# A change to a kernel

A Trainium2 kernel in Tile. Each change is traced through the code before it is run; then its result is given, and at the end why.

## The inputs

From the reference program:

~~~python
D_MODEL = 1024
BATCH = 1
SEQ = 1024
DEPTH = 1
CHUNK = 64
N_META = 16
EPS = 1e-6
POOL_GROUPS = 4
POOL_WINDOWS = (2, 4, 8, 16)
POOL_WIDTH = D_MODEL // 4
POOL_GDIM = POOL_WIDTH // POOL_GROUPS
CONV_WIDTH = D_MODEL // 4
CONV_KSIZE = 31
FOX_HEADS = 8
FOX_HEAD_DIM = 64
FOX_WIDTH = FOX_HEADS * FOX_HEAD_DIM
Q_BLOCK = 128
N_BRANCH = 3
IN_SPLITS = (POOL_WIDTH, CONV_WIDTH, CONV_WIDTH, FOX_WIDTH, FOX_WIDTH, FOX_WIDTH, FOX_HEADS, N_BRANCH * D_MODEL)
N_IN = sum(IN_SPLITS)
N_GROUPS = 4
EXPERTS_PER_GROUP = 4
N_EXPERTS = N_GROUPS * EXPERTS_PER_GROUP
TOP_K = 2
EXPERT_HIDDEN = D_MODEL // 4
MAX_STREAM_OFFSET = 4096
D_RNN = D_MODEL
LRU_BLOCK_W = 256
LRU_BLOCKS = D_RNN // LRU_BLOCK_W
CONV_W = 4
LRU_C = 8.0
MLA_HEADS = 16
V_HEAD = D_MODEL // MLA_HEADS
QK_NOPE = 64
QK_ROPE = 32
QK_HEAD = QK_NOPE + QK_ROPE
Q_LORA = 768
KV_LORA = 256
ROPE_THETA = 10000.0
N_BRANCH_2 = 2
IN_SPLITS_2 = (D_RNN, D_RNN, Q_LORA, KV_LORA, QK_ROPE, N_BRANCH_2 * D_MODEL)
def setup_inputs(seed=0):
    out = dict(first_inputs(seed))
    for name, value in second_inputs(seed + 1).items():
        if name != "x":
            out[name + "_2"] = value
    return out
def setup_inputs(seed=0):
    import zlib
    import numpy as np
    out = dict(_drawn_inputs(seed))
    spreads = {}
    factors = {'router_g_b': 3.791,
     'router_e_b': 6.258,
     'lru_ba_2': 54.642,
     'lru_bx_2': 33.655,
     'q_a_g_2': 4.033,
     'kv_a_g_2': 3.708,
     'q_norm_g_2': 4.871,
     'k_norm_g_2': 4.809,
     'router_group_b_2': 17.303,
     'router_expert_b_2': 13.926}
    for name, (base, spread) in spreads.items():
        noise = np.random.default_rng([zlib.crc32(name.encode()), seed]).standard_normal(out[name].shape)
        drawn = base * np.exp(spread * noise) if base else spread * noise
        out[name] = __import__('jax').numpy.asarray(drawn.astype(out[name].dtype))
    for name, factor in factors.items():
        out[name] = (out[name] * factor).astype(out[name].dtype)
    return out
~~~

## The kernel

This version passes the check below. Parts that the changes do not touch are left out, as marked.

~~~python
from contextlib import ExitStack
import numpy as np
import concourse.bass as bass
import concourse.tile as tile
from concourse import mybir
from concourse._compat import with_exitstack
F32 = mybir.dt.float32
F32R = mybir.dt.float32r
BF = mybir.dt.bfloat16
I32 = mybir.dt.int32
AF = mybir.ActivationFunctionType
OP = mybir.AluOpType
# ... lines 13 to 16 left out
D = 1024
# ... lines 18 to 21 left out
EPS = 1e-6
MLS, MLD, MLR = 3, 8, 18
class Side:
# ... lines 25 to 27 left out
    def add(self, tag, gen, after=-1):
        self.q.append((tag, gen, after))
    def step(self):
        tag, gen, _ = self.q[0]
        try:
            v = next(gen)
# ... lines 34 to 37 left out
        except StopIteration:
            self.q.pop(0)
# ... lines 40 to 80 left out
class Kern:
    def __init__(self, ctx, tc, A, out, dbg=None):
        self.ctx, self.tc, self.A, self.out, self.dbg_out = ctx, tc, A, out, dbg or {}
        nc = self.nc = tc.nc
        self.te, self.ve, self.ac, self.gp, self.sy = nc.tensor, nc.vector, nc.scalar, nc.gpsimd, nc.sync
        ent = ctx.enter_context
        self.cst = ent(tc.tile_pool(name="cst", bufs=1))
        self.slab = ent(tc.tile_pool(name="slab", bufs=1))
# ... lines 89 to 93 left out
        self.LD, self.LS = 3, 1
# ... lines 95 to 97 left out
        return self.slab.tile([128, SLOT], dt, name="s4", tag="s4", bufs=41)
    def h(self, dt=F32):
        return self.slab.tile([128, 512], dt, name="s2", tag="s2", bufs=8)
# ... lines 101 to 105 left out
    def s(self, n, dt=F32, tag="sm", bufs=12):
        return self.slab.tile([128, n], dt, name=f"{tag}{n}", tag=f"{tag}{n}", bufs=bufs)
# ... lines 108 to 114 left out
    def w_emit(self, i):
        loads, n, pool = self.wq[i]
        st = self.t()
        for dst, src in loads:
            if callable(src):
                src(dst(st))
            else:
                self.sy.dma_start(dst(st), src)
        self.wstage[i] = st
    def w_split(self, i):
        loads, n, pool = self.wq[i]
        st = self.wstage.pop(i)
        hi, lo = self.t(F32R), self.t(F32R)
        self.ac.activation(hi[:, :n], st[:, :n], AF.Copy)
# ... lines 129 to 133 left out
    def w_ahead(self):
        while self.wdma < min(len(self.wq), self.wi + self.LD + 1):
            self.w_emit(self.wdma)
            self.wdma += 1
        while self.wspl < min(self.wdma, self.wi + self.LS + 1):
            self.w_split(self.wspl)
            self.wspl += 1
    def w(self):
        self.w_ahead()
        r = self.wready.pop(self.wi)
        self.wi += 1
        return r
    def split(self, src, hi, lo):
        self.ac.activation(hi, src, AF.Copy)
# ... lines 148 to 151 left out
        ve, gp, A = self.ve, self.gp, self.A
# ... lines 153 to 175 left out
        gp.iota(self.io, pattern=[[1, 192]], base=0, channel_multiplier=0, allow_small_or_imprecise_dtypes=True)
        self.pcol = self.c([128, 1])
        gp.iota(self.pcol, pattern=[[1, 1]], base=0, channel_multiplier=1, allow_small_or_imprecise_dtypes=True)
        self.tid = self.c([128, 16])
        gp.iota(self.tid, pattern=[[0, 2], [1, 8]], base=0, channel_multiplier=0,
                allow_small_or_imprecise_dtypes=True)
# ... lines 182 to 206 left out
    def rstd_a(self, ss, n, width, rows=128):
        v, q = self.s(width)[:rows], self.s(width)[:rows]
        self.ve.tensor_scalar(v, ss, 1.0 / n, EPS, op0=OP.mult, op1=OP.add)
        self.ac.activation(q, v, AF.Sqrt)
        return v, q
    def rstd_b(self, v, q):
        ve = self.ve
        r = self.s(q.shape[-1])[:q.shape[0]]
        ve.reciprocal(r, q)
# ... lines 216 to 220 left out
    def rstd(self, ss, n, width, rows=128):
        return self.rstd_b(*self.rstd_a(ss, n, width, rows))
    def sumsq(self, x, ss, n=D):
        j = self.t()
        self.ac.activation(j[:x.shape[0], :n], x, AF.Square, accum_out=ss)
    def to_T(self, xs, half, g):
        for k in range(8):
# ... lines 228 to 231 left out
            self.ac.activation(self.uh[k][:, sl], ps, AF.Copy, scale=g[:, k:k + 1])
# ... lines 233 to 260 left out
    def attn_max(self, H, half):
# ... lines 262 to 264 left out
        for ii in range(4):
# ... lines 266 to 272 left out
            for j, (c0, c1, s0) in enumerate(ch):
# ... lines 274 to 280 left out
                self.ve.tensor_reduce(mx[:, ii, j:j + 1], ps[:, c0 - s0:c1 - s0], axis=AX.X, op=OP.max)
# ... lines 282 to 284 left out
        self.ve.tensor_reduce(m, mx, axis=AX.X, op=OP.max)
# ... lines 286 to 289 left out
        self.ac.activation(m8, ps[:4, :128], AF.Copy, scale=-1.0)
# ... lines 291 to 293 left out
    def attn_stream(self, units, side, lag=2):
        pend, later = [], []
        def pv(it):
            H, U, half, j, rows, c, pf, first, last = it
            if first:
                U["pv"] = self.p()
            o = U["pv"]
            self.mm(o[:66, c:], H["v"](j)[:rows], pf[:rows, c:], first, last and not c)
            if last:
# ... lines 303 to 305 left out
                f = H["done"](half, U.pop("pv"))
                if f:
                    later.append([8, f])
        for u, (tag, geth, half) in enumerate(units):
            side.unit = u
            side.ensure(tag)
            H = geth()
# ... lines 313 to 315 left out
            U = {}
            for n, j in enumerate(order):
# ... lines 318 to 337 left out
                while len(pend) > lag:
                    pv(pend.pop(0))
                for x in later:
                    x[0] -= 1
                while later and later[0][0] <= 0:
                    later.pop(0)[1]()
        while pend:
            pv(pend.pop(0))
        for x in later:
            x[1]()
    def attn_evac(self, y, hh, half, pv, rl):
        self.ac.activation(y[hh * 64:hh * 64 + 64, half * 512:half * 512 + 512], pv[:64, :], AF.Copy)
        r = 32 * (2 * hh + half)
        self.ac.activation(rl[r:r + 1, :], pv[64:65, :], AF.Copy)
# ... lines 352 to 357 left out
    def plan_one(self):
        A = self.A
# ... lines 360 to 394 left out
    def u_one(self):
        A = self.A
        self.uh = [self.t(F32R) for _ in range(8)]
        self.ul = [self.t(F32R) for _ in range(8)]
# ... lines 399 to 401 left out
        for half in range(2):
            xs = []
            ss = self.s(4)
            for i in range(4):
                xt = self.t()
                r0 = (half * 4 + i) * 128
                self.sy.dma_start(xt[:, :D], x[r0:r0 + 128, :])
                xs.append(xt)
                self.sumsq(xt[:, :D], ss[:, i:i + 1])
            r = self.rstd(ss, D, 4)
# ... lines 412 to 415 left out
        self.sy.dma_start(mt[:NM, :D], A["meta"])
        ss = self.s(4)
        self.sumsq(mt[:NM, :D], ss[:NM, 0:1])
        r = self.rstd(ss[:NM, 0:1], D, 1, NM)
# ... lines 420 to 423 left out
        for k in range(8):
            pk = ps[:, k * NM:(k + 1) * NM]
            self.ac.activation(self.uh[k][:, 0:NM], pk, AF.Copy, scale=g[:, k:k + 1])
            self.ve.scalar_tensor_tensor(self.ul[k][:, 0:NM], pk, g[:, k:k + 1], self.uh[k][:, 0:NM],
                                         op0=OP.mult, op1=OP.subtract)
    def v_one(self):
        A, ve, ac = self.A, self.ve, self.ac
        V = self.V = [self.t() for _ in range(5)]
# ... lines 432 to 434 left out
        for grp in range(2):
            W = [self.w() for _ in range(2)]
            nc_, a = (264, 8) if grp == 0 else (256, 0)
            for b in range(9):
# ... lines 439 to 451 left out
                ac.activation(hv[:, :, 0:64], pv, AF.Copy)
# ... lines 453 to 458 left out
    def forget(self, fg):
        ve, ac = self.ve, self.ac
# ... lines 461 to 465 left out
        ve.tensor_tensor(w, w, x, op=OP.min)
        ac.activation(w, w, AF.Exp)
        self.log1p(w, u, l, z)
        ve.tensor_scalar(z, x, 0.0, None, op0=OP.min)
# ... lines 470 to 472 left out
        for b in range(9):
# ... lines 474 to 477 left out
            ac.activation(fr[:8, c0:c0 + rows], ps[:8, :rows], AF.Copy, scale=-1.0)
        F = self.t()
        on = self.t()
        ve.memset(on[:8, :1040], 1.0)
        ve.tensor_tensor_scan(F[:8, :1040], on[:8, :1040], fr[:8, :1040], 0.0, op0=OP.mult, op1=OP.add)
        Fh, Fl = self.t(F32R), self.t(F32R)
        self.split(F[:8, :1040], Fh[:8, :1040], Fl[:8, :1040])
# ... lines 485 to 487 left out
    def log1p(self, w, u, l, z):
        ve = self.ve
        ve.tensor_scalar(u, w, 1.0, None, op0=OP.add)
        self.ac.activation(l, u, AF.Ln)
        ve.tensor_scalar(u, u, -1.0, None, op0=OP.add)
        ve.tensor_scalar(z, u, 0.0, None, op0=OP.is_equal)
        ve.tensor_add(u, u, z)
        ve.reciprocal(u, u)
# ... lines 496 to 499 left out
    def kq_one(self):
        ac = self.ac
        r = []
        for meta in (True, False):
# ... lines 504 to 506 left out
            for ps, n in ((pm, NM), (pa, 512), (pb, 512)):
                if ps is not None:
                    ac.activation(t[:, c0:c0 + n], ps[:, :n], AF.Copy)
# ... lines 510 to 512 left out
    def sets(self, r0, r1):
        st = [self.t(F32R) for _ in range(4)]
# ... lines 515 to 517 left out
    def sums(self):
        self.MX = [[self.slab.tile([128, 4, 3], F32, name="mx", tag="mx", bufs=4) for _ in range(2)]
                   for _ in range(2)]
# ... lines 521 to 526 left out
    def prep_one(self, KQ, SE, h, half, Hs):
        ac, ve = self.ac, self.ve
        k, q = KQ[h // 2]
        rs = slice((h % 2) * 64, (h % 2) * 64 + 64)
        if half == 0:
            qA, qB, kA, kB = SE[h % 2]
            H = Hs[h] = dict(n=h, qA=qA, qS=qB, kA=kA, kS=kB, KM=66, KF=67, sh=NM, mQ=self.mQ1, mT=self.mT1,
# ... lines 534 to 539 left out
        H = Hs[h]
        if half and h % 2:
            KQ.pop(h // 2)
        a, b = ((0, 528), (528, 1040))[half]
        ac.activation(H["kA"][0:64, a:b], k[rs, a:b], AF.Copy)
# ... lines 545 to 548 left out
        ac.activation(H["qA"][0:64, a:b], q[rs, a:b], AF.Copy, scale=0.125)
# ... lines 550 to 552 left out
        ac.activation(H["qS"][64:128, a:b], q[rs, a:b], AF.Copy, scale=0.125)
        yield 400
    def make_ys(self):
        self.ys = {}
        z = self.t()
        self.ve.memset(z, 0.0)
        for lay in self.lays:
            ys = self.ys[lay.E] = self.d([lay.RB + lay.MS * 128, D], F32, f"ys{lay.E}")
            for b in range(lay.MS):
                if b % 3 == 0:
                    yield
                self.sy.dma_start(ys[lay.RB + b * 128:lay.RB + (b + 1) * 128, :], z[:, :D])
    def attn_one(self):
        self.ycs = self.d([4, 128, T], F32, "ycs")
        Hs, Y = {}, {}
        def done(half, pv, h):
# ... lines 569 to 573 left out
            if hh and half:
                Y.pop(pr)
                rr = self.h()
                self.ve.reciprocal(rr, rl)
# ... lines 578 to 585 left out
        for pr in range(4):
            if pr == 2:
                self.LD, self.LS = 1, 0
                SE[0] = self.sets(64, 67)
                for half in range(2):
                    for _ in prep(0, half):
                        pass
            if pr == 3:
                for half in range(2):
                    for _ in self.attn_max(Hs[0], half):
                        pass
# ... lines 597 to 600 left out
    def attn_units(self, heads, prep, Hs, done):
        side = Side(0.5)
        def mx(h, half):
            yield from self.attn_max(Hs[h], half)
        units = []
        for n, h in enumerate(heads):
            def geth(h=h, end=n == len(heads) - 1):
                H = Hs[h]
                if end:
                    self.LD, self.LS = 3, 1
# ... lines 611 to 623 left out
    def conv_pool_in(self):
        A, ac, ve = self.A, self.ac, self.ve
        cw = self.cw = self.c([128, 2, 31])
        for c in range(2):
            self.gp.dma_start(cw[:, c, :], A["conv_w"][0][:, c * 128:(c + 1) * 128].rearrange("k p -> p k"))
        self.cgl, self.cpl = [], []
        for c in range(2):
# ... lines 631 to 634 left out
            for ps, c0, n in ((vm, 14, NM), (va, 30, 512), (vb, 542, 512)):
                ac.activation(tv[:, c0:c0 + n], ps[:, :n], AF.Copy)
# ... lines 637 to 649 left out
        for c in range(2):
            pa, pb, pm = self.projT(self.w(), True)
            a = self.t()
            for ps, c0, n in ((pm, 0, NM), (pa, NM, 512), (pb, NM + 512, 512)):
                ac.activation(a[:, c0:c0 + n], ps[:, :n], AF.Copy)
            self.cpl.append(a)
    def conv_one(self):
        A, ac, ve, cw = self.A, self.ac, self.ve, self.cw
        cb, lg, lb = (self.col(A[n][0], 2) for n in ("conv_b", "conv_ln_g", "conv_ln_b"))
        y = []
        for c in range(2):
            gl, a = self.cgl[c], self.t()
            ve.tensor_scalar(a[:, :T], gl[:, 0:T], cw[:, c, 0:1], cb[:, c:c + 1], op0=OP.mult, op1=OP.add)
            yield 700
            for k in range(1, 31):
                ve.scalar_tensor_tensor(a[:, :T], gl[:, k:k + T], cw[:, c, k:k + 1], a[:, :T],
# ... lines 666 to 669 left out
        for half in range(2):
# ... lines 671 to 683 left out
            ve.tensor_scalar(v, ps, EPS, None, op0=OP.add)
            ac.activation(r, v, AF.Sqrt)
            ve.reciprocal(r, r)
# ... lines 687 to 706 left out
        A, ac, ve = self.A, self.ac, self.ve
# ... lines 708 to 745 left out
    def merge_one(self):
        ac, ve = self.ac, self.ve
# ... lines 748 to 754 left out
        def branch(W, o, ys, nk, g, first, m):
            pa, pb = self.ytile(W, o, ys, nk)
            for ps, half in ((pa, 0), (pb, 1)):
                sl = slice(half * 512, half * 512 + 512)
                if first:
# ... lines 760 to 763 left out
        def gate():
            pa, pb, _ = self.projT(self.w())
# ... lines 766 to 772 left out
        for m in range(8):
            next(zero, None)
            next(zero, None)
# ... lines 776 to 780 left out
        for _ in zero:
            pass
# ... lines 783 to 794 left out
    def ytile(self, W, o, ys, nk):
        wh, wl = W
        pa, pb = self.p(), self.p()
        for k in range(nk):
            ks = slice(o + k * 128, o + k * 128 + 128)
            for w, j in ((wh, 0), (wh, 1), (wl, 0)):
                f, e = k == 0 and w is wh and j == 0, k == nk - 1 and w is wl
                self.mm(pa, w[:, ks], ys[k][j][:, 0:512], f, e)
                self.mm(pb, w[:, ks], ys[k][j][:, 512:1024], f, e)
# ... lines 804 to 806 left out
    def mix_out(self, resid, g_ffn, wr_g, wr_e, br_g, br_e, lay, tag):
        ac, ve, te = self.ac, self.ve, self.te
# ... lines 809 to 822 left out
        self.hk = []
        def load(half):
            st = []
            for c in range(4):
                t = self.t()
                for j in range(2):
                    self.sy.dma_start(t[:, j * 512:j * 512 + 512], self.ms[2 * c + j][:, half * 512:half * 512 + 512])
# ... lines 830 to 835 left out
        def router(i, h, r):
            vT = self.t()
            for q in range(2):
# ... lines 839 to 842 left out
                ac.activation(vT[:, q * 512:(q + 1) * 512], ps, AF.Copy)
# ... lines 844 to 847 left out
        def row(i):
            h = self.t()
            self.sy.dma_start(h[:, :D], resid[i * 128:i * 128 + 128, :])
            self.hk.append(h)
# ... lines 852 to 855 left out
        for i in range(8):
# ... lines 857 to 862 left out
            h = self.hk[i]
# ... lines 864 to 889 left out
            if i > 5:
                next(ch, None)
            ve.tensor_add(h[:, 0:512], h[:, 0:512], p0)
            ve.tensor_add(h[:, 512:1024], h[:, 512:1024], p1)
            ss = self.s(1)
            self.sumsq(h[:, :D], ss)
            r = self.rstd(ss, D, 1)
# ... lines 897 to 902 left out
            if i == 5:
                ch = self.choose(L, lay, 0, 4, R_)
                next(ch)
            if i == 7:
                ch = self.choose(L, lay, 4, 7, R_)
                next(ch)
        self.LS, self.LD = 0, 6 * lay.NP - 1
        self.w_ahead()
        router(*pend)
        next(ch)
        c7 = self.choose(L, lay, 7, 8, R_)
        next(c7)
        next(ch, None)
        next(c7)
        next(c7, None)
        ch = c7 = None
        return vs, self.route(L, lay, R_, tag)
    def choose(self, L, lay, t0, t1, R):
        ac, ve, te = self.ac, self.ve, self.te
# ... lines 922 to 924 left out
        arena, at = self.t(), [0]
# ... lines 926 to 936 left out
        def red(x, op, o=None):
            o = mk() if o is None else o
            ve.tensor_reduce(o, x, axis=AX.X, op=op)
            return o
        def first(x, m, k, oh):
            io = self.io[:, None, :k].to_broadcast([128, n, k])
            e = mk(k)
            ve.tensor_tensor(e, x, bc(m, k), op=OP.is_equal)
            ve.scalar_tensor_tensor(e, io, float(-k), e, op0=OP.add, op1=OP.mult)
            i = red(e, OP.min)
            ve.scalar_tensor_tensor(oh, io, float(-k), bc(i, k), op0=OP.add, op1=OP.is_equal)
            return oh
        ts = slice(t0, t1)
        gl = L[:, ts, 0:4]
        ohg = first(gl, red(gl, OP.max, R["gm"][:, ts]), 4, mk(4))
# ... lines 952 to 955 left out
        ohs = [first(es, red(es, OP.max, R["m1"][:, ts]), EG, mk(EG))]
        ve.scalar_tensor_tensor(es, ohs[0], NEG, es, op0=OP.mult, op1=OP.add)
        ohs.append(first(es, red(es, OP.max, R["m2"][:, ts]), EG, mk(EG)))
        for k in range(2):
            ve.tensor_tensor(R["A"][:, k, ts, :].rearrange("p t (g j) -> p t g j", g=4),
                             ohg[:, :, :, None].to_broadcast([128, n, 4, EG]),
                             ohs[k][:, :, None, :].to_broadcast([128, n, 4, EG]), op=OP.mult)
        ve.tensor_tensor(R["Ab"][:, ts, :], R["A"][:, 0, ts, :], R["A"][:, 1, ts, :], op=OP.add)
        for t in range(t0, t1):
            ve.tensor_tensor(R["S"][:, t + 1, :], R["S"][:, t, :], R["Ab"][:, t, :], op=OP.add)
        if t1 == 8:
            ve.tensor_copy(R["S"][:, 9, :], R["S"][:, 8, :])
        yield
        cum = self.p()
        te.matmul(cum[:, :n * E], self.onesb, R["S"][:, ts, :].rearrange("p t e -> p (t e)"), start=True, stop=False)
        te.matmul(cum[:, :n * E], self.upper, R["Ab"][:, ts, :].rearrange("p t e -> p (t e)"), start=False, stop=True)
        bt = self.slab.tile([128, 2 * SLOT], BF, name="s4", tag="s4", bufs=41)
        C2 = bt[:, :4 * n * E].rearrange("p (k t c e) -> p k t c e", k=2, t=n, c=2)
        R1 = bt[:, 4 * n * E:4 * n * E + 2 * n * W].rearrange("p (k t r) -> p k t r", k=2, t=n)
        for k in range(2):
# ... lines 976 to 979 left out
            ac.activation(C2[:, k, :, 0, :], Ak, AF.Copy, scale=self.pcol[:, 0:1])
        for k in range(2):
            ve.tensor_tensor(C2[:, k, :, 1, :], R["A"][:, k, ts, :], bc(self.tid[:, ts], E), op=OP.mult)
# ... lines 983 to 989 left out
    def route_new(self, lay):
        E, sm, ve, gp = lay.E, self.slab, self.ve, self.gp
# ... lines 992 to 1002 left out
        R["S"] = bt[:, 8 * E:18 * E].rearrange("p (t e) -> p t e", e=E)
        R["ec"] = bt[:, 18 * E:18 * E + 1]
        gp.memset(R["S"][:, 0, :], 0.0)
        gp.tensor_scalar(up, self.pcol, float(E), None, op0=OP.is_ge)
        gp.tensor_scalar(R["wc"], up, 127.0, 1.0, op0=OP.mult, op1=OP.add)
        gp.tensor_scalar(pm, up, float(-E), None, op0=OP.mult)
        gp.tensor_tensor(pm, pm, self.pcol, op=OP.add)
# ... lines 1010 to 1027 left out
    def route(self, L, lay, R, tag):
        ve, te = self.ve, self.te
# ... lines 1030 to 1037 left out
        te.matmul(tr[:E2, 0:E], self.onesb[:, :E2], R["S"][:, 8, :], start=True, stop=True)
        te.matmul(tr[:E2, E:E + 2], R["S"][:, 8:10, :].rearrange("p t e -> p (t e)"), self.onesb[:, 0:2],
# ... lines 1040 to 1043 left out
        ve.tensor_scalar(cmp, kr, kc, None, op0=OP.is_gt)
        ve.tensor_reduce(pos, cmp, axis=AX.X, op=OP.add)
# ... lines 1046 to 1058 left out
    def route_rest(self, L, lay, R, tag, r, tr, ar, bt):
        ac, ve, te, gp = self.ac, self.ve, self.te, self.gp
        E, MS, RB = lay.E, lay.MS, lay.RB
# ... lines 1062 to 1073 left out
        for t, c in ((R["cap"], cap), (R["base"], base)):
            ve.tensor_tensor(tmp, perm, t[:E], op=OP.mult)
            ve.tensor_reduce(c, tmp, axis=AX.X, op=OP.add)
        ve.tensor_sub(nov, n, cap)
        ve.tensor_scalar(nov, nov, 0.0, 127.0, op0=OP.max, op1=OP.add)
# ... lines 1079 to 1081 left out
        for _ in range(4):
# ... lines 1083 to 1089 left out
        for _ in range(4):
# ... lines 1091 to 1095 left out
        at = self.t()
# ... lines 1097 to 1105 left out
        tok = [mk(16) for _ in range(3)]
        Af = R["A"].rearrange("p k t e -> p (k t) e")
        for j in range(3):
            big = self.t()[:, :16 * E].rearrange("p (a e) -> p a e", e=E)
            ve.tensor_tensor(big, Af, tab[:, j, None, :].to_broadcast([128, 16, E]), op=OP.mult)
            ve.tensor_reduce(tok[j], big, axis=AX.X, op=OP.add)
# ... lines 1112 to 1116 left out
        ve.tensor_tensor(cap, rk, cap, op=OP.is_ge)
# ... lines 1118 to 1120 left out
        slot = sm.tile([128, 16], I32, name="slot", tag="slot", bufs=1)
# ... lines 1122 to 1133 left out
        ac.activation(C2[:, :, 0, :], C1, AF.Copy, scale=self.pcol[:, 0:1])
# ... lines 1135 to 1137 left out
        R1 = self.slab.tile([128, 2 * SLOT], BF, name="s4", tag="s4", bufs=41)[:, :2048]
# ... lines 1139 to 1143 left out
        for _ in range(4):
# ... lines 1145 to 1156 left out
        cw = sm.tile([128, 16], F32, name="cw", tag="cw", bufs=1)
# ... lines 1158 to 1161 left out
        ve.tensor_reduce(pg, dg, axis=AX.X, op=OP.add)
        ve.reciprocal(pg, pg)
        ve.tensor_sub(d, R["m2"], R["m1"])
        ac.activation(d, d, AF.Exp)
        ve.tensor_scalar(q, d, 1.0, None, op0=OP.add)
        ve.reciprocal(q, q)
        ve.tensor_mul(cw[:, 0:8], pg, q)
        ve.tensor_mul(cw[:, 8:16], cw[:, 0:8], d)
# ... lines 1170 to 1174 left out
        ve.tensor_reduce(ei, cmp, axis=AX.X, op=OP.add)
# ... lines 1176 to 1178 left out
        ve.tensor_scalar(p4, self.pcol, 4.0, None, op0=OP.mult)
# ... lines 1180 to 1186 left out
        r.update(slot=slot, nr=nr, lix=lix, cw=cw, wi=wi)
    def plan_moe(self, w1, w3, w2, lay, box):
# ... lines 1189 to 1193 left out
        def src(a, p, k):
            if p < lay.NP:
                return a[p, k]
            def go(dst):
# ... lines 1198 to 1201 left out
                self.sy.dma_start(dst, a[bass.ds(val[p], 1), k].rearrange("o p f -> (o p) f"))
# ... lines 1203 to 1207 left out
                self.w_add([(al, src(a2, p, k2))], 1024, k2 == 1)
    def moe(self, r, vs):
        ac, ve, te, gp = self.ac, self.ve, self.te, self.gp
        lay = r["lay"]
        ys = self.ys[lay.E]
        X, Hn, HT, XG, WK = {}, {}, {}, {}, {}
        def gather(b):
            XG[b] = []
            for j, (s, n) in enumerate(lay.units(b)):
                x = self.t()
                gp.indirect_dma_start(out=x[:n, :D], out_offset=None, in_=vs,
                                      in_offset=bass.IndirectOffsetOnAxis(ap=r["idx"][:n, j, b:b + 1], axis=0))
                XG[b].append((x[:n], self.idn[:n, :n], s, n))
        def xT(b):
            X[b] = []
            for x, idn, s, n in XG.pop(b):
                xh, xl = self.t(F32R), self.t(F32R)
                m = 512 // n
                for q in range(0, 8, m):
                    ps, w = self.p(), min(m, 8 - q) * n
                    for k in range(q, min(q + m, 8)):
                        te.transpose(ps[:, (k - q) * n:(k - q + 1) * n], x[:, k * 128:(k + 1) * 128], idn)
                    sl = slice(q * n, q * n + w)
                    ac.activation(xh[:, sl], ps[:, :w], AF.Copy)
                    ve.tensor_sub(xl[:, sl], ps[:, :w], xh[:, sl])
                X[b].append((xh, xl, s, n))
        def up(b):
            U = X.pop(b)
            P = [self.p() for _ in U]
            for kk in range(4):
                wh, wl = self.w()
                next(gen, None)
                for k in range(2):
                    for ps, (xh, xl, s, n) in zip(P, U):
                        ks = slice((2 * kk + k) * n, (2 * kk + k + 1) * n)
                        for x, w in ((xh, wh), (xh, wl), (xl, wh)):
                            rhs = w[:, :1024].rearrange("p (w k h) -> p w k h", w=2, k=2)[:, :, k, :]
                            te.matmul(ps[:n].rearrange("p (w h) -> p w h", w=2), x[:, ks], rhs,
                                      start=kk == 0 and k == 0 and x is xh and w is wh,
                                      stop=kk == 3 and k == 1 and x is xl)
            Hn[b] = []
            for ps, (_, _, s, n) in zip(P, U):
                h = self.h()
                ac.activation(h[:n, 0:256], ps[:n, 0:256], AF.Silu)
                ve.tensor_mul(h[:n, 256:512], h[:n, 0:256], ps[:n, 256:512])
                Hn[b].append((h, s, n))
        def hT(b):
            HT[b] = []
            for h, s, n in Hn.pop(b):
                ps = self.p()
                for k in range(2):
                    te.transpose(ps[:, k * n:(k + 1) * n], h[:n, 256 + k * 128:256 + (k + 1) * 128], self.idn[:n, :n])
                t = self.h(F32R)
                ac.activation(t[:, 0:2 * n], ps[:, 0:2 * n], AF.Copy)
                ve.tensor_sub(t[:, 256:256 + 2 * n], ps[:, 0:2 * n], t[:, 0:2 * n])
                HT[b].append((t, s, n))
        def down(b):
            W = WK.pop(b)
            for t, s, n in HT.pop(b):
                p0, p1 = self.p(), self.p()
                for k in range(2):
                    wh, wl = W[k]
                    hh, hl = t[:, k * n:k * n + n], t[:, 256 + k * n:256 + k * n + n]
                    for a, w in ((hh, wh), (hh, wl), (hl, wh)):
                        f, e = k == 0 and a is hh and w is wh, k == 1 and a is hl
                        self.mm(p0[:n], a, w[:, 0:512], f, e)
                        self.mm(p1[:n], a, w[:, 512:1024], f, e)
                y = self.t()
                ac.activation(y[:n, 0:512], p0[:n], AF.Copy)
                ac.activation(y[:n, 512:1024], p1[:n], AF.Copy)
                gp.dma_start(ys[s:s + n, :], y[:n, :D])
        O = lay.order
        gen = r.pop("gen")
        gather(O[0])
        gather(O[1])
        xT(O[0])
        for i, b in enumerate(O):
            if i + 2 < len(O):
                gather(O[i + 2])
            if i + 1 < len(O):
# ... lines 1288 to 1293 stand in the diff
                down(O[i - 1])
        hT(O[-1])
        down(O[-1])
        return ys
    def moe_rest(self, r, vs, ys, w1, w3, w2):
        ac, ve, te, gp = self.ac, self.ve, self.te, self.gp
        lay = r["lay"]
        g1 = w1.rearrange("e (p kk k) h -> (e p kk) (k h)", kk=4, k=2)
        g3 = w3.rearrange("e (p kk k) h -> (e p kk) (k h)", kk=4, k=2)
        g2 = w2.rearrange("e r d -> (e r) d")
        def gather(dst, src, ix):
            gp.indirect_dma_start(out=dst, out_offset=None, in_=src,
                                  in_offset=bass.IndirectOffsetOnAxis(ap=ix, axis=0))
        n = self.nc.values_load(r["nr"][0:1, 0:1], min_val=0, max_val=lay.MS)
        with self.tc.For_i(0, n, 1) as i:
            ix, wx = self.s(1, I32, tag="lx", bufs=1), self.s(6, I32, tag="lw", bufs=1)
            ve.tensor_copy(ix, r["lix"][:, bass.ds(i, 1)])
            ve.tensor_copy(wx, r["wi"][:, bass.ds(i, 1), :].rearrange("p o c -> p (o c)"))
            x = self.t()
            gather(x[:, :D], vs, ix[:, 0:1])
            xh, xl = self.t(F32R), self.t(F32R)
            for q in range(2):
                ps = self.p()
                for k in range(4):
                    kk = 4 * q + k
                    te.transpose(ps[:, k * 128:(k + 1) * 128], x[:, kk * 128:(kk + 1) * 128], self.idn)
                self.split(ps, xh[:, q * 512:q * 512 + 512], xl[:, q * 512:q * 512 + 512])
            ps = self.p()
            for kk in range(4):
                st, wh, wl = self.t(), self.t(F32R), self.t(F32R)
                gather(st[:, 0:512], g1, wx[:, kk:kk + 1])
                gather(st[:, 512:1024], g3, wx[:, kk:kk + 1])
                self.split(st[:, :D], wh[:, :D], wl[:, :D])
                for k in range(2):
                    ks = slice((2 * kk + k) * 128, (2 * kk + k) * 128 + 128)
                    for a, w in ((xh, wh), (xh, wl), (xl, wh)):
                        te.matmul(ps.rearrange("p (w h) -> p w h", w=2), a[:, ks],
                                  w[:, :1024].rearrange("p (w k h) -> p w k h", w=2, k=2)[:, :, k, :],
                                  start=kk == 0 and k == 0 and a is xh and w is wh,
                                  stop=kk == 3 and k == 1 and a is xl)
            h = self.h()
            ac.activation(h[:, 0:256], ps[:, 0:256], AF.Silu)
            ve.tensor_mul(h[:, 256:512], h[:, 0:256], ps[:, 256:512])
            ps = self.p()
            for k in range(2):
                te.transpose(ps[:, k * 128:(k + 1) * 128], h[:, 256 + k * 128:256 + (k + 1) * 128], self.idn)
            t = self.h(F32R)
            self.split(ps[:, 0:256], t[:, 0:256], t[:, 256:512])
            p0, p1 = self.p(), self.p()
            for k in range(2):
                st, wh, wl = self.t(), self.t(F32R), self.t(F32R)
                gather(st[:, :D], g2, wx[:, 4 + k:5 + k])
                self.split(st[:, :D], wh[:, :D], wl[:, :D])
                hh, hl = t[:, k * 128:k * 128 + 128], t[:, 256 + k * 128:256 + k * 128 + 128]
                for a, w in ((hh, wh), (hh, wl), (hl, wh)):
                    f, e = k == 0 and a is hh and w is wh, k == 1 and a is hl
                    self.mm(p0, a, w[:, 0:512], f, e)
                    self.mm(p1, a, w[:, 512:1024], f, e)
            y = self.t()
            ac.activation(y[:, 0:512], p0, AF.Copy)
            ve.tensor_copy(y[:, 512:1024], p1)
            self.sy.dma_start(ys[bass.ds(i * 128 + lay.RB, 128), :], y[:, :D])
    def fetch(self, i, r, ys):
        t = []
        for k in range(2):
            y = self.t()
            self.gp.indirect_dma_start(out=y[:, :D], out_offset=None, in_=ys,
                                       in_offset=bass.IndirectOffsetOnAxis(
                                           ap=r["slot"][:, 8 * k + i:8 * k + i + 1], axis=0))
            t.append(y)
        return t
    def combine(self, i, r, t):
        h = self.hk[i]
        for k in range(2):
            self.ve.scalar_tensor_tensor(h[:, :D], t[k][:, :D], r["cw"][:, 8 * k + i:8 * k + i + 1], h[:, :D],
                                         op0=OP.mult, op1=OP.add)
        return h
    def plan_two(self):
        A = self.A
        wk = A["w_in_2"][0].rearrange("(k p) c -> p k c", p=128)
        def colt(c0):
            self.w_add([(lambda t: t[:, :1024].rearrange("p (k c) -> p k c", k=8), wk[:, :, c0:c0 + 128])], 1024)
        wa = A["lru_wa_2"][0].rearrange("b (i p) j -> b p i j", p=128)
        wx = A["lru_wx_2"][0].rearrange("b (i p) j -> b p i j", p=128)
        for hb in range(4):
            for base in (0, 1024):
                for c in (2 * hb, 2 * hb + 1):
                    colt(base + c * 128)
            self.w_add([(lambda t: t[:, 0:512].rearrange("p (i j) -> p i j", i=2), wa[hb]),
                        (lambda t: t[:, 512:1024].rearrange("p (i j) -> p i j", i=2), wx[hb])], 1024)
            for base in (4128, 3104):
                for c in (2 * hb, 2 * hb + 1):
                    colt(base + c * 128)
        for c in range(6):
            colt(2048 + c * 128)
        for k0, nk in ((0, 3), (3, 3), (6, 2)):
            self.w_add([(lambda t, nk=nk: t[:, :288 * nk].rearrange("p (k c) -> p k c", k=nk),
                         wk[:, k0:k0 + nk, 2816:3104])], 288 * nk)
        wq = A["w_uq_2"][0].rearrange("(k p) c -> p k c", p=128)
        wv = A["w_ukv_2"][0].rearrange("(k p) c -> p k c", p=128)
        for g in range(4):
            for j in range(3):
                self.w_add([(lambda t: t[:, :768].rearrange("p (k c) -> p k c", k=2),
                             wq[:, 2 * j:2 * j + 2, g * 384:(g + 1) * 384])], 768)
        for g in range(4):
            self.w_add([(lambda t: t[:, :1024].rearrange("p (k c) -> p k c", k=2),
                         wv[:, :, g * 512:(g + 1) * 512])], 1024)
# ... lines 1401 to 1407 stand in the diff
        self.x2 = self.d([T, D], F32, "x2")
# ... lines 1409 to 1466 stand in the diff
        A, ac, ve = self.A, self.ac, self.ve
        cw = self.c([128, 8, 4])
        for k in range(4):
            self.gp.dma_start(cw[:, :, k], A["conv_w_2"][0][k].rearrange("(c p) -> p c", p=128))
        cb, ba, bx, lam = (self.col(A[n][0], 8) for n in ("conv_b_2", "lru_ba_2", "lru_bx_2", "lru_lambda_2"))
        w, u, l, z = (self.s(8, tag="la", bufs=4) for _ in range(4))
        ve.tensor_scalar(w, lam, -1.0, None, op0=OP.mult)
        ve.tensor_tensor(w, w, lam, op=OP.min)
        ac.activation(w, w, AF.Exp)
        self.log1p(w, u, l, z)
        ve.tensor_scalar(z, lam, -1.0, 0.0, op0=OP.mult, op1=OP.max)
        ve.tensor_add(l, l, z)
        sp = self.c([128, 8])
        ve.tensor_scalar(sp, l, -4.0, None, op0=OP.mult)
        self.yas = self.d([8, 128, T], F32, "yas")
        self.g1s = self.d([8, 128, T], F32, "g1s")
        side = Side(0.7, 4000.0)
        def rec(c, r, x, g, gr):
            th, om, sq = self.t(), self.t(), self.t()
            ac.activation(th[:, :T], r[:, :T], AF.Tanh, scale=sp[:, c:c + 1])
            ve.tensor_scalar(om[:, :T], th[:, :T], -1.0, 1.0, op0=OP.mult, op1=OP.add)
            ac.activation(sq[:, :T], th[:, :T], AF.Sqrt, scale=-1.0)
            yield 700
            for half in range(2):
                sl = slice(half * 512, half * 512 + 512)
                ve.reciprocal(om[:, sl], om[:, sl])
                yield 3300
            ve.tensor_mul(x[:, :T], x[:, :T], g[:, :T])
            yield 1150
            ve.scalar_tensor_tensor(sq[:, :T], sq[:, :T], 2.0, om[:, :T], op0=OP.mult, op1=OP.mult)
            yield 1150
            ve.tensor_mul(x[:, :T], x[:, :T], sq[:, :T])
            yield 1150
            ve.scalar_tensor_tensor(th[:, :T], th[:, :T], 1.0, om[:, :T], op0=OP.add, op1=OP.mult)
            yield 1150
            ve.tensor_tensor_scan(r[:, :T], th[:, :T], x[:, :T], 0.0, op0=OP.mult, op1=OP.add)
            yield 1150
            if c == 0:
                self.dbg("lru0", r[:, :T])
            ve.tensor_mul(gr[:, :T], gr[:, :T], r[:, :T])
            yield 1150
        def fin(c, g, gr):
            ve.tensor_mul(g[:, :T], g[:, :T], gr[:, :T])
            self.gp.dma_start(self.yas[c], g[:, :T])
            yield 1150
        def gate(bias=None):
            pa, pb, _ = self.projT(self.w())
            g = self.t()
            ac.activation(g[:, 0:512], pa, AF.Sigmoid)
            ac.activation(g[:, 512:1024], pb, AF.Sigmoid)
            return g
        self.hook = side.pull
        def proj():
            if self.pre:
                W, pa = self.pre.pop(0)
                return pa, self.proj_half(W, 1)
            return self.projT(self.w())[:2]
        for hb in range(4):
            xa, xs, gr = [], [], []
            for c in (2 * hb, 2 * hb + 1):
                pa, pb = proj()
                xr = self.t()
                self.gp.memset(xr[:, 0:4], 0.0)
                ac.activation(xr[:, 4:516], pa, AF.Copy)
                ac.activation(xr[:, 516:1028], pb, AF.Copy)
                a = self.t()
                ve.tensor_scalar(a[:, :T], xr[:, 4:4 + T], cw[:, c, 3:4], cb[:, c:c + 1], op0=OP.mult, op1=OP.add)
                for k in (2, 1, 0):
                    ve.scalar_tensor_tensor(a[:, :T], xr[:, 1 + k:1 + k + T], cw[:, c, k:k + 1], a[:, :T],
                                            op0=OP.mult, op1=OP.add)
                hi, lo = self.t(F32R), self.t(F32R)
                self.split(a[:, :T], hi[:, :T], lo[:, :T])
                xa.append(a)
                xs.append((hi, lo))
            xr = a = hi = lo = None
            for c in (2 * hb, 2 * hb + 1):
                pa, pb = proj()
                g = self.t()
                ac.activation(g[:, 0:512], pa, AF.Gelu_apprx_tanh)
                ac.activation(g[:, 512:1024], pb, AF.Gelu_apprx_tanh)
# ... lines 1547 to 1577 left out
    def rotary(self):
        A, ac, ve, lt = self.A, self.ac, self.ve, self.lt
# ... lines 1580 to 1590 left out
        ang = next(an)
# ... lines 1592 to 1599 left out
        for shift in (0.25, 0.0):
            k = next(an)
# ... lines 1602 to 1604 left out
            r = next(an)
# ... lines 1606 to 1611 left out
            o = next(an)
# ... lines 1613 to 1625 left out
    def latents(self):
        A, ac, ve = self.A, self.ac, self.ve
# ... lines 1628 to 1632 left out
        for c in range(6):
            pa, pb, _ = self.projT(self.w())
            hi, lo = self.t(F32R), self.t(F32R)
            for ps, half in ((pa, 0), (pb, 1)):
                sl = slice(half * 512, half * 512 + 512)
                ac.activation(hi[:, sl], ps, AF.Copy, scale=gq[:, c:c + 1])
# ... lines 1639 to 1653 left out
        self.LD, self.LS = 1, 0
        W.append(self.w())
        sk = [self.s(4, tag="lk", bufs=2) for _ in range(2)]
        kt = [self.t(), self.t()]
        def fin(half):
            r = self.rstd(sk[half], 256, 4)
# ... lines 1660 to 1662 left out
            for c in range(2):
# ... lines 1664 to 1671 left out
                ac.activation(hi[:, sl], ps, AF.Copy, scale=gv[:, c:c + 1])
                ve.scalar_tensor_tensor(lo[:, sl], ps, gv[:, c:c + 1], hi[:, sl], op0=OP.mult, op1=OP.subtract)
            kt[half] = None
        for i in range(8):
# ... lines 1676 to 1686 left out
            ac.activation(kt[i // 4][:, (i % 4) * 256:(i % 4) * 256 + 256], ps[:, :256], AF.Copy)
# ... lines 1688 to 1693 left out
        ss = self.s(8, tag="lt", bufs=2)
        ve.tensor_copy(ss, ps[:, :16].rearrange("p (t o) -> p t o", o=2)[:, :, 0])
        self.rq = lt[:, 1024:1032]
        ve.tensor_copy(self.rq, self.rstd(ss, 768, 8))
# ... lines 1698 to 1703 left out
        ve.tensor_reduce(self.kss, q[:, :256].rearrange("p (t c) -> p t c", t=8), axis=AX.X, op=OP.add)
# ... lines 1705 to 1713 left out
    def rope(self, x1, x2, tb, o1, o2, a, n):
        ve = self.ve
# ... lines 1716 to 1721 left out
        for j, x in enumerate((x1, x2, x1, x2)):
            ve.tensor_tensor(v[j], x, tb[j], op=OP.mult)
        ve.tensor_tensor(o1, v[0], v[1], op=OP.subtract)
        ve.tensor_tensor(o2, v[2], v[3], op=OP.add)
    def q_two(self):
        ac, ve = self.ac, self.ve
        self.qd = self.d([8, 2, 128, 4, 192], F32, "qd")
        for g in range(4):
            W = [self.w() for _ in range(3)]
            for ip in range(4):
# ... lines 1732 to 1737 left out
                for ii in range(2):
# ... lines 1739 to 1748 left out
                    ac.activation(q[:, ii * 384:ii * 384 + 384], pq[:, :384], AF.Copy, scale=self.rq[:, i:i + 1])
                sq = self.t()
                ac.activation(sq[:, :768], q[:, :768], AF.Square)
                ve.tensor_reduce(st, sq[:, :768].rearrange("p (a c) -> p a c", c=96), axis=AX.X, op=OP.add)
                r = self.rstd(st, 96, 8)
# ... lines 1754 to 1757 left out
                for pr in range(2):
                    self.sy.dma_start(self.qd[2 * g + pr, ip // 2, :, 2 * (ip % 2):2 * (ip % 2) + 2, :],
                                      qv[:, :, 2 * pr:2 * pr + 2, :].rearrange("p i h c -> p i (h c)"))
        self.qc = None
    def kv_two(self):
        ac, ve = self.ac, self.ve
        self.kd = self.d([8, 2, 128, 4, 192], F32, "kd")
        self.v2 = [self.t() for _ in range(8)]
# ... lines 1766 to 1768 left out
        def stage1(g, W, S):
            S["st"] = st = self.s(32, tag="st", bufs=2)
            for ip in range(4):
                k = self.t()
                kv = k[:, :768].rearrange("p (i h c) -> p i h c", i=2, h=4)
                for ii in range(2):
# ... lines 1775 to 1784 left out
                    ac.activation(kv[:, ii, :, 0:64], pkv[:, :, 0:64], AF.Copy)
                    vv = self.v2[i][:, g * 264:g * 264 + 264].rearrange("p (h c) -> p h c", h=4)
                    ac.activation(vv[:, :, 0:64], pkv[:, :, 64:128], AF.Copy)
# ... lines 1788 to 1790 left out
                ve.tensor_reduce(sv, s2.rearrange("p (i h c) -> p i h c", i=2, h=4), axis=AX.X, op=OP.add)
                S[ip] = kv
                yield
        def stage2(g, S):
            st = S["st"]
            sv = st.rearrange("p (t h) -> p t h", t=8)
            ve.tensor_tensor(sv, sv, self.kss[:, :, None].to_broadcast([128, 8, 4]), op=OP.add)
            r = self.rstd(st, 96, 32)
            for ip in range(4):
                kv = S.pop(ip)
# ... lines 1801 to 1806 left out
                for pr in range(2):
                    self.sy.dma_start(self.kd[2 * g + pr, ip // 2, :, 2 * (ip % 2):2 * (ip % 2) + 2, :],
                                      kv[:, :, 2 * pr:2 * pr + 2, :].rearrange("p i h c -> p i (h c)"))
                yield
        prev = None
        for g in range(5):
            S = {}
            a = stage1(g, self.w(), S) if g < 4 else iter(())
            b = stage2(g - 1, prev) if g else iter(())
            prev = S
# ... lines 1817 to 1822 left out
            if g == 3:
                for half in range(2):
                    for _ in self.prep_two(RW, SE, 0, half, Hs):
                        pass
            for ip in range(4):
                next(a, None)
                next(b, None)
                if g == 3 and ip == 1:
                    for half in range(2):
                        for _ in self.attn_max(Hs[0], half):
                            pass
# ... lines 1834 to 1836 left out
    def raw_two(self, RW, pr, half):
        r = []
        for src in (self.kd, self.qd):
            t = self.t()
            self.sy.dma_start(t[:, :768], src[pr, half].rearrange("p i c -> p (i c)"))
            r.append(t)
        RW[(pr, half)] = r
    def prep_two(self, RW, SE, h, half, Hs):
        ac, ve = self.ac, self.ve
        pr, hh = divmod(h, 2)
        if half == 0:
            qA, qB, kA, kB = SE[hh]
            H = Hs[h] = dict(n=h, qA=qA, qB=qB, kA=kA, kB=kB, KM=96, KF=97, sh=0, mQ=self.mQ2, mT=self.mT2,
# ... lines 1850 to 1853 left out
        H = Hs[h]
        sl = slice(half * 512, half * 512 + 512)
        raw = RW[(pr, half)]
        for src, a, b in ((raw[0], "kA", "kB"), (raw[1], "qA", "qB")):
# ... lines 1858 to 1864 left out
            else:
                ac.activation(H[a][:96, sl], ps[:96], AF.Copy, scale=self.qcol[:96])
# ... lines 1867 to 1874 left out
    def attn_two(self):
        ve, gp = self.ve, self.gp
# ... lines 1877 to 1879 left out
        def done(half, pv, h):
# ... lines 1881 to 1885 left out
            if hh and half:
                Y.pop(c)
                rr = self.h()
                ve.reciprocal(rr, rl)
                ya, g1 = self.t(), self.t()
                self.sy.dma_start(ya[:, :T], self.yas[c])
                self.sy.dma_start(g1[:, :T], self.g1s[c])
# ... lines 1893 to 1902 left out
    def run(self):
        A = self.A
# ... lines 1905 to 1917 left out
        self.LD, self.LS = 3, 1
# ... lines 1919 to 1924 left out
        self.LS, self.LD = MLS, MLD
        ys = self.moe(b1["r"], vs)
        self.moe_rest(b1["r"], vs, ys, A["exp_w1"][0], A["exp_w3"][0], A["exp_w2"][0])
        self.LS, self.LD = 1, 3
        self.join(b1["r"], ys)
        self.lru()
        self.LD, self.LS = 2, 2
        self.latents()
        self.LD, self.LS = 5, 3
        self.q_two()
        self.LD, self.LS = 2, 1
        self.kv_two()
        self.attn_two()
        self.LD, self.LS = 3, 1
        vs, b2["r"] = self.mix_out(self.x2, A["norm_ffn_g_2"][0], A["router_group_w_2"][0],
                             A["router_expert_w_2"][0], A["router_group_b_2"][0], A["router_expert_b_2"][0],
                             l2, "2")
        self.LS, self.LD = MLS, MLD
        ys = self.moe(b2["r"], vs)
        self.moe_rest(b2["r"], vs, ys, A["w_gate_2"][0], A["w_up_2"][0], A["w_down_2"][0])
        F = {i: self.fetch(i, b2["r"], ys) for i in range(6)}
        for i in range(8):
            h = self.combine(i, b2["r"], F.pop(i))
            self.sy.dma_start(self.out[0][i * 128:(i + 1) * 128, :], h[:, :D])
            if i + 6 < 8:
                F[i + 6] = self.fetch(i + 6, b2["r"], ys)
# ... lines 1951 to 1959 left out
def kernel(**inputs):
    import concourse.bacc as _bacc
    from concourse.bass_utils import run_bass_kernel_spmd as _run
# ... lines 1963 to 1973 left out
~~~

## The check

Each version is built for the chip and then run in the instruction-level simulator with its race detector on. The run must end, and the outputs must be finite and agree with the reference within bounds. A version can fail by a data race, a semaphore race, a deadlock, NaN or inf, wrong values, a read of memory that it has not written, or a refusal by the build. The simulator fills memory that was never written with NaN and refuses most reads of bytes that still belong to an earlier tile. Tile gives a tile its slot at its first write; tiles of one tag take their slots in the order in which the code first writes them, while other ready work may be reordered; a deadlock over slots is found when the kernel is built.

## Change 1, to the kernel above

~~~diff
--- before.py
+++ after.py
@@ -1288,6 +1288,8 @@
                 xT(O[i + 1])
             if i:
                 hT(O[i - 1])
+            if i == len(O) - 1:
+                self.LS, self.LD = 2, 4
             up(b)
             WK[b] = [self.w() for _ in range(2)]
             if i:
@@ -1401,7 +1403,11 @@
         for k in range(8):
             self.w_add([(lambda t: t[:, :1024], A["w_out_2"][0][k * 128:(k + 1) * 128, :])], 1024)
     def join(self, r, ys):
-        A, ve = self.A, self.ve
+        A, ve, ac = self.A, self.ve, self.ac
+        F, X, Q = {}, {}, {}
+        AH = 3
+        for i in range(AH):
+            F[i] = self.fetch(i, r, ys)
         fg = self.t()
         self.bcast(A["final_g"], D, fg)
         g = self.col(A["norm_mix_g_2"][0], 8)
@@ -1409,58 +1415,80 @@
         self.uo = 0
         self.uh = [self.t(F32R) for _ in range(8)]
         self.ul = [self.t(F32R) for _ in range(8)]
-        F, S, X = {}, {}, {}
-        AH = 4
-        for i in range(AH):
-            F[i] = self.fetch(i, r, ys)
+        cw = r["cw"]
         def first(i, ss):
             h, (y0, y1) = self.hk[i], F.pop(i)
-            cw = r["cw"]
             ve.scalar_tensor_tensor(h[:, :D], y0[:, :D], cw[:, i:i + 1], h[:, :D], op0=OP.mult, op1=OP.add)
+            yield
             ve.scalar_tensor_tensor(h[:, :D], y1[:, :D], cw[:, 8 + i:9 + i], h[:, :D], op0=OP.mult, op1=OP.add)
             self.sumsq(h[:, :D], ss[:, i % 2:i % 2 + 1])
+            yield
             ve.tensor_tensor(y0[:, :D], h[:, :D], fg[:, :D], op=OP.mult)
             self.sumsq(y0[:, :D], ss[:, 2 + i % 2:3 + i % 2])
             X[i] = (y0, y1)
             if i + AH < 8:
                 F[i + AH] = self.fetch(i + AH, r, ys)
-        def factors(ss):
-            q = self.rstd(ss[:, 0:2], D, 2)
-            w = self.s(2)
-            ve.tensor_mul(w, q, q)
+            yield
+        def second(p, ss):
+            f = [self.s(2) for _ in range(6)]
+            def rstd(x, v, q, o):
+                ve.tensor_scalar(v, x, 1.0 / D, EPS, op0=OP.mult, op1=OP.add)
+                ac.activation(q, v, AF.Sqrt)
+                yield
+                ve.reciprocal(o, q)
+                yield
+                ve.tensor_mul(q, o, o)
+                yield
+                ve.tensor_mul(q, q, v)
+                yield
+                ve.tensor_scalar(q, q, -0.5, 1.5, op0=OP.mult, op1=OP.add)
+                yield
+                ve.tensor_mul(o, o, q)
+                yield
+            v, q, o, w, o2, t = f
+            yield from rstd(ss[:, 0:2], v, q, o)
+            ve.tensor_mul(w, o, o)
+            yield
             ve.tensor_mul(w, w, ss[:, 2:4])
-            t = self.rstd(w, D, 2)
-            ve.tensor_mul(t, t, q)
-            return q, t
-        def second(i, q, t):
-            x, z = X.pop(i)
-            h = self.hk[i]
-            self.ac.activation(z[:, :D], x[:, :D], AF.Copy, scale=t[:, i % 2:i % 2 + 1])
-            ve.tensor_scalar(h[:, :D], x[:, :D], q[:, i % 2:i % 2 + 1], None, op0=OP.mult)
-            self.sy.dma_start(self.x2[i * 128:(i + 1) * 128, :], h[:, :D])
-            self.hk[i] = z
+            yield
+            yield from rstd(w, v, q, o2)
+            ve.tensor_mul(t, o2, o)
+            yield
+            for i in (2 * p, 2 * p + 1):
+                x, z = X.pop(i)
+                h = self.hk[i]
+                ac.activation(z[:, :D], x[:, :D], AF.Copy, scale=t[:, i % 2:i % 2 + 1])
+                self.gp.tensor_scalar(h[:, :D], x[:, :D], o[:, i % 2:i % 2 + 1], None, op0=OP.mult)
+                self.sy.dma_start(self.x2[i * 128:(i + 1) * 128, :], h[:, :D])
+                self.hk[i] = z
+            yield
+        def drain(g):
+            for _ in g or ():
+                pass
         self.pre = []
-        for p in range(5):
-            if p < 4:
-                ss = self.s(4)
-                first(2 * p, ss)
-            if p:
-                q, t = factors(prev)
-            if p < 4:
-                first(2 * p + 1, ss)
-            if p:
-                second(2 * p - 2, q, t)
-                second(2 * p - 1, q, t)
-            prev = ss
+        sec = None
+        for p in range(4):
+            ss = self.s(4)
+            for i in (2 * p, 2 * p + 1):
+                for _ in first(i, ss):
+                    for _ in range(3):
+                        if sec and next(sec, 1):
+                            sec = None
+            drain(sec)
+            sec = second(p, ss)
+            if p == 1:
+                pass
             if p == 2:
                 self.to_T(self.hk[0:4], 0, g)
-            if p == 3:
                 self.hk[0:4] = [None] * 4
+                self.LS = self.LD = 0
                 for _ in range(4):
                     W = self.w()
                     self.pre.append((W, self.proj_half(W, 0)))
+        drain(sec)
         self.to_T(self.hk[4:8], 1, g)
         X = None
+        self.LS, self.LD = 1, 3
         h = z = self.hk = None
         self.dbg("x2", self.x2)
     def lru(self):
~~~

### Trace

1. The diff, hunk by hunk.
- `moe`: on the last trip, before `up(b)`, `self.LS, self.LD` become 2, 4. This touches how many `s4` tiles the weight queue holds ahead.
- `join` head: `ac` is bound, the dicts `F, X, Q` are created, and `AH` goes from 4 to 3. Three `fetch` calls (six `s4` tiles) now come before `fg`, `uh` and `ul`.
- `first` becomes a generator with three yields and the same arithmetic.
- `factors` and the old `second` merge into a generator `second(p, ss)`. It has six `s(2)` tiles (tag `sm2`, 12 slots) and an inline `rstd`, and the x2 product moves from Vector to `gp.tensor_scalar`.
- The loop runs p = 0..3. `to_T` of half 0 and the four `w()`/`proj_half` calls both sit at p == 2 with `LS = LD = 0`. After the last `to_T`, `LS, LD = 1, 3` is set.

2. Weight queue under smaller look-ahead. Could a weight be popped before it is split? `w_ahead` emits while `self.wdma < min(len(self.wq), self.wi + self.LD + 1)` and splits while `self.wspl < min(self.wdma, self.wi + self.LS + 1)`. With both 0, index `wi` is still emitted and split before `self.wready.pop(self.wi)`. Where counters already lie further ahead, the loops do nothing. In the last `moe` trip six `w()` calls follow (four in `up`, two for `WK`), each served by the same rule. A callable source (`val[p]`) is never emitted earlier than before, so a value it needs is not read sooner. The second `moe` call uses the same branch near the end of its queue, where `min(len(self.wq), ...)` bounds it. This closes.

3. How many weights stay ahead after the first `moe`? Let W be `wi` on entry to the last trip. The sixth call sees wi = W+5, so wdma reaches W+10 and wspl W+8. After it wi = W+6, leaving at most four ahead: two split (four tiles) and two staged (two tiles), six `s4` tiles. Whether `plan_two` has already been queued then is in left-out lines. If it has not, the number is zero, so both cases are carried below.

4. Generator protocol. Does `next(sec, 1)` end `sec` too early? Every `yield` in `second` yields None, which is falsy; only exhaustion returns 1. Yields: `rstd` 6, `w` 2, `rstd` 6, `t` 1, after the row loop 1, in all 16. So the 16th `next` runs the row loop and the 17th exhausts. Two rows times three yields times three give 18 calls, so `sec` becomes None inside the third yield of row 2p+1. On p = 0 `sec` is None and `drain(None)` iterates `()`. At p = 1, `second(0)` runs during `first(2)` and `first(3)`; at p = 2, `second(1)` runs. When `to_T(self.hk[0:4], 0, g)` comes, `hk[0..3]` have all been replaced by `z`. `second(2)` runs during p = 3, and the final `drain(sec)` runs all of `second(3)` before `to_T(self.hk[4:8], 1, g)`. No row is transposed unnormalised.

5. The arithmetic. `rstd` forms v = x/D + EPS, q = sqrt(v), o = 1/q, then q = o·o, q·v, -0.5q + 1.5, and o·q, one Newton step towards 1/sqrt(v). First call: `ss[:, 0:2]` gives o. Then w = o·o·`ss[:, 2:4]`, and the second call reuses v and q as scratch but writes `o2`, so `o` survives for `ve.tensor_mul(t, o2, o)` and for the x2 product. `z` = x·t and `h` = x·o, as in the removed `second`. `ss` columns are all written by `first` of both rows before `second(p, ss)` is started, since `sec = second(p, ss)` comes after the loop over both rows. Whether the left-out tail of `rstd_b` does the same Newton step is not visible; the printed formula is correct by itself.

6. Names in `second`. `X.pop(i)` returns `(y0, y1)` stored by `first`, and x = y0 holds h·fg. `z` = y1 was last read by the second accumulation of `first`; its overwrite by ACT is a write-after-read that Tile tracks. `X` is set to None only after the last drain. `Q` is never used.

7. The new Pool operation. `self.gp.tensor_scalar(h[:, :D], x[:, :D], o[:, i % 2:i % 2 + 1], None, op0=OP.mult)` has all operands in SBUF, fp32, 128 partitions; the scalar is a [128, 1] column. The Trainium skill's PSUM page bars GpSimd from PSUM, and nothing here is there. The passing kernel uses Pool `tensor_scalar` with immediates; the Trainium skill does not say outright that Pool takes a pointer scalar. No printed rule refuses it, leaving a small residual doubt. Each Pool core reads and writes its own partitions, and the following `sy.dma_start` of `h` is ordered by Tile's semaphores, as are the Vector write of `o` and the accumulations into `h` before it.

8. The `s4` slots, 41. Is there a moment when a first write needs a slot only freed by something later?
- Start: `hk` 8, ahead 6, F0..F2 6, `fg` 1, sum 21, plus a `sumsq` scratch.
- First trip: rows 0 and 1 fetch F3 and F4, giving 25. Rows 2 and 3 fetch F5 and F6, giving 29. Then `second(0)` releases two y0 and two old `h`: 25.
- Middle trip: row 4 fetches F7, giving 27; row 5 none. `second(1)` releases four: 23.
- `to_T` first writes `uh` and `ul`, 16: 39, with one scratch 40, within 41.
- The transposes of `to_T`, the last accesses of the old `hk[0:4]`, then free four: 35. The two staged weights split: at most 37 momentarily, 8 tiles ending in `pre`.
- Last trip: no fetch; `second(2)` and `second(3)` only release.
With nothing ahead the peak at `to_T` is 33, and each `w()` adds a stage and two halves after the four are freed, at most 38. Both fit.

9. Do Python references keep tiles alive too long? A tile's release depends on all its accessors, not on Python references, so `second` suspended at its last yield with x and h of one row holds no slot. The same goes for `first`'s y0 and y1. Left-out lines could hold further `s4` tiles; none shows up in the printed ones.

10. Small tags. `sm2`: six per `second`, drained before the next starts, so 12 suffice. `sm4` holds at most two live `ss` of 12.

11. PSUM. Four `proj_half` results stay in `pre` while `to_T` of half 1 allocates; the removed code held the same four there. `p()` itself is left out. During p = 3 no PSUM tile is opened. `proj_half(W, 0)` reads half 0 of `uh`/`ul`, written just before.

12. Downstream. `lru` pops four `pre` entries for hb = 0, matching the four `colt` weights at the head of `plan_two`; the fifth `w()` then finds `LD = 3` and emits the `lru_wa`/`lru_wx` load itself. The order of weights is unchanged.

13. Weighing. No fault was followed to a failure. The riskiest new access is the first write of `ul` in `to_T` under the slot limit, closed by the count of 40 against `bufs=41` after `self.LS, self.LD = 2, 4`; next comes the Pool product with a pointer scalar. A slot deadlock from unseen holders is the leading residual risk. The forecast is that the version will pass.

Verdict before the run: it passes the check (chance of passing: 81 in 100).

### Result

The version passed the check.

## Why change 1 passed

A near version deadlocked:

~~~text
DeadlockException: Deadlock detected!
Tile s4_10026 (needed by I-10028, InstTensorTensor from kernel.py::132) is waiting for a slot of tag 's4' (without tag= or offset=, a tile's tag is its name) of pool 'slab' (bufs=41); all of that tag's slots are held by s4_10025, s4_6215, s4_6332, s4_6447, s4_6566, s4_9457, s4_9469, s4_9482, s4_9484, s4_9485, s4_9497, s4_9499, s4_9500, s4_9503, s4_9505, s4_9506, s4_9763, s4_9768, s4_9769, s4_9770, s4_9771, s4_9772, s4_9773, s4_9774, s4_9775, s4_9776, s4_9777, s4_9778, s4_9779, s4_9780, s4_9781, s4_9782, s4_9783, s4_9792, s4_9796, s4_9807, s4_9811, s4_9836, s4_9840, s4_9861, s4_9865.
[cut]
~~~

From that version to this one:

~~~diff
--- before.py
+++ after.py
@@ -1289,4 +1289,6 @@
             if i:
                 hT(O[i - 1])
+            if i == len(O) - 1:
+                self.LS, self.LD = 2, 4
             up(b)
             WK[b] = [self.w() for _ in range(2)]
@@ -1404,5 +1406,5 @@
         A, ve, ac = self.A, self.ve, self.ac
         F, X, Q = {}, {}, {}
-        AH = 4
+        AH = 3
         for i in range(AH):
             F[i] = self.fetch(i, r, ys)
@@ -1480,4 +1482,5 @@
                 self.to_T(self.hk[0:4], 0, g)
                 self.hk[0:4] = [None] * 4
+                self.LS = self.LD = 0
                 for _ in range(4):
                     W = self.w()
@@ -1486,4 +1489,5 @@
         self.to_T(self.hk[4:8], 1, g)
         X = None
+        self.LS, self.LD = 1, 3
         h = z = self.hk = None
         self.dbg("x2", self.x2)
~~~

The near version stuck at the first weight split in `w_split` inside the p == 2 loop of `self.w()`, by count on the third call. `pre` keeps every split pair, so those slots do not come back there.

The near version's message matches this count. Likely holders:
- four old `hk` rows (`s4_6215` to `s4_6566`);
- 11 weight tiles (`s4_9457` to `s4_9506`), which is eight ahead with LS, LD = 3, 8: three split pairs and five stages;
- `fg` (`s4_9763`);
- 16 `uh`/`ul` (`s4_9768` to `s4_9783`);
- eight fetched tiles of rows 4 to 7.

That is 40. `hi` (`s4_10025`) takes the 41st and `lo` (`s4_10026`) waits. The stage can be freed only after `lo` is written.

Here `self.LS, self.LD = 2, 4` leaves four ahead, six tiles, so the loop starts at 35. `self.LS = self.LD = 0` stops new stages. The third call peaks at 37, the fourth at 38, within `bufs=41`. By count, not run: with only the first line, LS, LD = 1, 3 reaches 42 on the fourth call; with only the second, the 11 tiles also reach 42. `AH = 3` does not change this point: rows 4 to 7 are all fetched by then either way.

The rule, a slot at first write and freed only by its holders, is in the check's text and the message.

On a chip. No chip run of this version is shown, and a pass in the simulator leaves that open.

The trace in hindsight. The forecast was right. Step 8 decided it, with step 3's six tiles.

False in step 8: "at most 37 momentarily". With two weights split and two staged, 35 rises to 37 on the third call, falls to 36, then reaches 38 on the fourth. Its 33 at `to_T` with nothing ahead leaves out the scratch; with it the sum is 34.

Step 13 put the main risk on `ul` in `to_T` at 40. The near version got past `to_T`, although the same sum, scratch included, gives 45 there, and stuck in the weight split; the likely reason is that transposes may run ahead and free rows.

Step 3 left open whether `plan_two` is queued in time; the 11 holders make it likely that it is. Step 7's doubt over a pointer scalar on Pool is settled for the build and simulator only. Steps 9 and 11 leaned on left-out lines.

To carry over. When a change keeps split weights in a list, count the slots of their tag at each later split, including both halves beside the stage still held, and the look-ahead inherited from the phase before.
